# A change to a kernel

A Trainium2 kernel in raw Bass. Each change is traced through the code before it is run; then its result is given, and at the end why.

## The inputs

From the reference program:

~~~python
D_MODEL = 1024
BATCH = 1
SEQ = 512
DEPTH = 2
N_GROUPS = 4
GROUP_WIDTH = D_MODEL // N_GROUPS
D_MIX = N_GROUPS * GROUP_WIDTH
HEAD_DIM = 64
CHUNK = 64
EPS = 1e-6
MASK_VALUE = -1e30
MIN_POS = 1e-30
HA = GROUP_WIDTH // HEAD_DIM
DK_A = HEAD_DIM
DV_A = HEAD_DIM
HB = GROUP_WIDTH // HEAD_DIM
DK_B = HEAD_DIM // 2
DV_B = HEAD_DIM
GLA_GATE_RANK = 16
GLA_GATE_NORMALIZER = 16.0
HC = GROUP_WIDTH // HEAD_DIM
MLA_Q_RANK = 256
MLA_KV_RANK = 128
MLA_NOPE = 64
MLA_ROPE = 32
MLA_V = HEAD_DIM
ROPE_THETA = 10000.0
Q_BLOCK = 128
HD = GROUP_WIDTH // HEAD_DIM
DK_D = HEAD_DIM
DV_D = HEAD_DIM
GDN_CONV = 4
D_FF = 2816
FFN_CONV = 3
IN_SPLITS = (
    HA * DK_A, HA * DK_A, HA * DV_A, HA * DV_A,
    HB * DK_B, HB * DK_B, HB * DV_B, GLA_GATE_RANK, HB * DV_B,
    MLA_Q_RANK, MLA_KV_RANK, MLA_ROPE,
    HD * DK_D, HD * DK_D, HD * DV_D, HD, HD, HD * DV_D,
)
D_IN = sum(IN_SPLITS)
N_A_LAYERS = DEPTH // 2
N_B_LAYERS = DEPTH - N_A_LAYERS
MAIN_W = (3 * D_MODEL) // 4
def setup_inputs(seed=0):
    out = dict(first_inputs(seed))
    for name, value in second_inputs(seed + 1).items():
        if name != "x":
            out[name + "_2"] = value
    return out
def setup_inputs(seed=0):
    import zlib
    import numpy as np
    out = dict(_drawn_inputs(seed))
    spreads = {}
    factors = {'mla_q_norm_g': 2.733,
     'mem_2': 2.969,
     'a_norm_2': 8.0,
     'a_q_norm_2': 8.0,
     'a_k_norm_2': 8.0,
     'a_lambda_q1_2': 8.0,
     'a_lambda_k1_2': 6.183,
     'a_lambda_k2_2': 5.481,
     'a_subln_2': 8.0,
     'kv_norm_2': 8.0,
     'b_norm_2': 8.0,
     'mem_norm_2': 8.0,
     'mem_w_kv_2': 2.918,
     'mem_q_norm_2': 8.0,
     'mem_k_norm_2': 8.0}
    for name, (base, spread) in spreads.items():
        noise = np.random.default_rng([zlib.crc32(name.encode()), seed]).standard_normal(out[name].shape)
        drawn = base * np.exp(spread * noise) if base else spread * noise
        out[name] = jnp.asarray(drawn.astype(out[name].dtype))
    for name, factor in factors.items():
        out[name] = (out[name] * factor).astype(out[name].dtype)
    return out
~~~

## The kernel

This version passes the check below. Parts that the changes do not touch are left out, as marked.

~~~python
import numpy as np
import concourse.bass as bass
from concourse import mybir
from contextlib import ExitStack
F32 = mybir.dt.float32
F32R = mybir.dt.float32r
BF16 = mybir.dt.bfloat16
ACT = mybir.ActivationFunctionType
ALU = mybir.AluOpType
AX = mybir.AxisListType
P = 128
S = 512
D = 1024
KD = D // P
TT = S // P
DEPTH = 2
HEAD = 64
# ... lines 18 to 22 left out
MEM = 256
# ... lines 24 to 28 left out
class Plan:
    def __init__(self):
        self.blocks = []
        self.units = []
        self.first = {}
# ... lines 34 to 100 left out
GATE = 8
# ... lines 102 to 251 left out
class Order:
    def __init__(self, eng, sem):
        self.eng, self.sem, self.count = eng, sem, {}
    def __call__(self, ins, sem=None):
        sem = sem or self.sem
        ins.then_inc(sem, 1)
        self.count[sem.num] = self.count.get(sem.num, 0) + 1
# ... lines 259 to 261 left out
        self.count[sem.num] = self.count.get(sem.num, 0) + 1
class Chain:
    def __init__(self, order):
        self.order, self.last = order, None
# ... lines 266 to 269 left out
    def __call__(self, ins, sem=None):
        sem = sem or self.order.sem
        ins.then_inc(sem, 1)
        count = self.order.count
        count[sem.num] = count.get(sem.num, 0) + 1
# ... lines 275 to 279 left out
class Banks:
    def __init__(self, banks, ready, used):
        self.banks, self.ready, self.used = banks, ready, used
        self.filled = self.taken = 0
# ... lines 284 to 295 left out
class Ring:
    def __init__(self, banks, ready, emptied):
        self.banks, self.ready, self.done = banks, ready, emptied
        self.filled = 0
# ... lines 300 to 311 left out
class Chip:
# ... lines 313 to 320 left out
    def __init__(self, nc, ctx):
        self.nc = nc
        self.w_loaded = [ctx.enter_context(nc.semaphore(f"w_loaded{b}")) for b in range(RING)]
        sems = lambda names, s: {n: ctx.enter_context(nc.semaphore(f"{n}_{s}")) for n in names}
        self.flags, self.spare = sems(self.SIGNALS + self.DELTA_SIGNALS, 0), sems(self.SIGNALS, 1)
        bases = {}
        def sb(name, cols):
            tensor = ctx.enter_context(nc.sbuf_tensor(name, [P, cols], F32))
            bases[name] = nc.sbuf_base - 4 * cols
            return tensor
        self.ring = sb("ring", RING * SLOT_BLOCKS * P)
        self.xT = sb("xT", KD * S)
        self.hT = sb("hT", KD * S)
        self.oT = sb("oT", KD * S)
        self.const = sb("const", CONST_COLS)
        self.small = sb("small", max(SMALL_COLS, SMALL2_COLS))
        self.lbt = sb("lbt", 4 * DEPTH)
        self.lbc = sb("lbc", 4)
        self.arena = sb("arena", ARENA * S)
        self.stat = sb("stat", 64)
        self.eye_b, self.causal_b = (ctx.enter_context(nc.sbuf_tensor(n, [P, P], BF16))[:, :] for n in ("eye_b", "causal_b"))
        self.banks = ctx.enter_context(nc.psum_tensor("banks", [P, 8 * 512], F32))
        self.psum = [self.banks[:, 512 * i:512 * (i + 1)] for i in range(8)]
        rounded = lambda name, n: [nc.alloc_sbuf_tensor_at(f"{name}_r{i}", [P, S], F32R, offset=bases[name] + 4 * S * i)[:, :]
                                   for i in range(n)]
        self.hT_r, self.oT_r, self.arena_r = rounded("hT", KD), rounded("oT", KD), rounded("arena", ARENA)
        same = lambda name: nc.alloc_sbuf_tensor_at(f"{name}_r", [P, CONST[name][1]], F32R, offset=bases["const"] + 4 * CONST[name][0])[:, :]
        self.decay_r, self.eye_r, self.upper_r = same("decay"), same("eye"), same("upper")
# ... lines 349 to 352 left out
    def o(self, k):
        return self.oT[:, k * S:(k + 1) * S]
    def t(self, i, n=1):
        return self.arena[:, i * S:(i + n) * S]
# ... lines 357 to 375 left out
    def sem(self, name):
        return self.flags[name]
# ... lines 378 to 385 left out
class Stream:
    def __init__(self, chip, plan, slot_of):
        self.chip, self.plan, self.slot_of = chip, plan, slot_of
        self.free_after = {i + RING: plan.last_unit_of(i) for i in range(plan.slots - RING)}
# ... lines 390 to 427 left out
class Split:
    def __init__(self, chip, stream, u0, u1, tiles, before=0):
        self.chip, self.stream, self.tiles, self.before = chip, stream, tiles, before
        units = stream.plan.units
        b, end = units[u0][1], units[u1 - 1][1] + units[u1 - 1][2]
        self.chunks, self.chunk_of = [], {}
        while b < end:
            n = min(SPLIT_BLOCKS, end - b, SLOT_BLOCKS - b % SLOT_BLOCKS)
            for i in range(n):
                self.chunk_of[b + i] = (len(self.chunks), i)
            self.chunks.append((b, n))
            b += n
        self.used, inner = [], 0
        for b, n in self.chunks:
            last = max(u for u in range(u0, u1) if units[u][1] < b + n)
            if units[last][1] + units[last][2] == b + n:
                self.used.append((last, "dense_ready", before + last - u0 + 1))
            else:
                inner += 1
                self.used.append((last, "part_used", inner))
        self.hi_made = self.lo_made = 0
# ... lines 449 to 454 left out
    def scalar(self, act, u):
        self.scalar_chunks(act, len(list(self.until(0, u))))
    def vector(self, vec, u):
        self.vector_chunks(vec, len(list(self.until(0, u))))
    def scalar_chunks(self, act, count):
        for c in range(self.hi_made, count):
            b, n = self.chunks[c]
            self.stream.arrived(act, b)
            if c >= len(self.tiles):
                _, sem, count = self.used[c - len(self.tiles)]
                act.wait_ge(self.chip.sem(sem), count)
# ... lines 466 to 468 left out
    def vector_chunks(self, vec, count):
        for c in range(self.lo_made, count):
# ... lines 471 to 492 left out
def split_product_steps(chip, pe, split, u, rhs, each=None):
    _, b0, nk = split.stream.plan.units[u]
    bank = chip.dense.fill(pe)
# ... lines 496 to 512 left out
def product_steps(chip, pe, stream, u, rhs, m=P, each=None):
    _, b0, nk = stream.plan.units[u]
    bank = chip.dense.fill(pe)
# ... lines 516 to 528 left out
def dense_evac(chip, act, ops):
    bank = chip.dense.take(act)
    for i, (func, scale, dst, rows) in enumerate(ops):
        ins = act.activation(dst, bank[rows, :], func, scale=scale)
        if i == len(ops) - 1:
            ins.then_inc(chip.sem("dense_used"), 1)
class Meanwhile:
    def __init__(self, chip, stream, u0, u1, evac, rhs):
        self.chip, self.stream, self.u0, self.u1, self.evac, self.rhs = chip, stream, u0, u1, evac, rhs
        self.made = self.emptied = u0
        self.walk = None
    def steps(self, pe):
# ... lines 541 to 545 left out
    def tensor(self, pe, n=99, blocks=None):
        self.walk = self.walk or self.steps(pe)
        if blocks:
            for _ in range(blocks):
                next(self.walk, None)
            return
        goal = min(self.made + n, self.u1)
        while self.made < goal:
            if next(self.walk, None) is None:
                return
    def scalar(self, act, n=99):
        for u in range(self.emptied, min(self.emptied + n, self.u1)):
            dense_evac(self.chip, act, self.evac[u - self.u0])
            self.emptied = u + 1
# ... lines 560 to 565 stand in the diff
    act.activation(sq[i % 2][:, 0:src.shape[1]], src, ACT.Square).then_inc(chip.sem("sq_ready"), 1)
def norm_sum(chip, pe, i, sq, width=S):
    if i and i % KD == 0:
        pe.wait_ge(chip.sem("rstd_ready"), i // KD)
    pe.wait_ge(chip.sem("sq_ready"), i + 1)
    pe.matmul(chip.psum[NORM_BANK][:, 0:width], chip.c("ones"), sq[i % len(sq)][:, 0:width], start=i % KD == 0,
              stop=i % KD == KD - 1).then_inc(chip.sem("sums_ready"), 1)
def norm_rstd(chip, act, order, n, r, count=KD, size=D, width=S):
    act.wait_ge(chip.sem("sums_ready"), (n + 1) * count)
    order(act.activation(r, chip.psum[NORM_BANK][:, 0:width], ACT.Ln, bias=chip.c("eps"), scale=1.0 / size))
    order(act.activation(r, r, ACT.Exp, scale=-0.5), chip.sem("rstd_ready"))
def rstd(chip, act, order, dst, bank, size, done, bias="eps"):
    order(act.activation(dst, bank, ACT.Ln, bias=chip.c(bias)[0:dst.shape[0]], scale=1.0 / size), chip.sem("t_used"))
    order(act.activation(dst, dst, ACT.Exp, scale=-0.5), done)
X_RSTD = 43
MISC, DR, DC, DZ, DZS = 0, 1, 7, 13, 15
# ... lines 582 to 585 left out
def input_stage(chip, stream, l, small_dram):
# ... lines 587 to 592 left out
    evac += [[(ACT.Copy, 1.0, chip.t(DZ + i), ALL), (ACT.Sigmoid, 1.0, chip.t(DZS + i), ALL)] for i in range(2)]
    raw, cv, sq = ([chip.t(b + i) for i in range(n)] for b, n in ((DR, 6), (DC, 6), (DSQ, 4)))
    hi, lo = chip.o_r, lambda k: chip.t_r(DZS + 2 + k)
    split = Split(chip, stream, u0 + 1, u1, pairs_of(chip.t_r, DZS + 2 + KD, 4), before=1)
    with nc.Block() as block:
# ... lines 598 to 602 left out
        def _(act):
# ... lines 604 to 607 left out
            for i, ops in enumerate(evac):
# ... lines 609 to 611 left out
                if 0 <= i - 2 < 6:
                    act.wait_ge(chip.sem("conv_ready"), i - 1)
                    act.activation(raw[i - 2], cv[i - 2], ACT.Sigmoid).then_inc(chip.sem("sig_ready"), 1)
                if 0 <= i - 3 < 4:
                    act.wait_ge(chip.sem("silu_ready"), i - 2)
                    act.activation(sq[i - 3], cv[i - 3], ACT.Square).then_inc(chip.sem("sq_ready"), 1)
        @block.vector
        def _(vec):
# ... lines 620 to 628 left out
            for i in range(1, len(evac)):
                split.vector(vec, u0 + i)
                if 0 <= i - 2 < 6:
                    n = i - 2
                    w = lambda j: chip.s("conv_d", 4 * n + j)
                    vec.wait_ge(chip.sem("dense_used"), i)
                    v(vec.tensor_scalar(cv[n], raw[n], w(3), None, ALU.mult))
                    for j in range(1, 4):
                        v(vec.scalar_tensor_tensor(cv[n][:, j:], raw[n][:, :S - j], w(3 - j), cv[n][:, j:], ALU.mult, ALU.add),
                          chip.sem("conv_ready") if j == 3 else None)
                if 0 <= i - 3 < 6:
                    vec.wait_ge(chip.sem("sig_ready"), i - 2)
# ... lines 641 to 653 left out
def delta_stage(chip, stream):
# ... lines 655 to 670 left out
    sq = [chip.t(DSQ + i) for i in range(4)]
# ... lines 672 to 699 left out
    with nc.Block() as block:
# ... lines 701 to 870 left out
            pe.wait_ge(chip.sem("q_ready"), 2)
# ... lines 872 to 900 left out
            pe.wait_ge(chip.sem("sq_ready"), 2)
# ... lines 902 to 962 left out
                               ACT.Square).then_inc(chip.sem("sq_ready"), 1)
# ... lines 964 to 968 left out
        def _(vec):
            v = Order(vec, chip.sem("vec_step"))
            tt, stt, ts = vec.tensor_tensor, vec.scalar_tensor_tensor, vec.tensor_scalar
# ... lines 972 to 1045 left out
                free(tt(QE[h], q[h], EB[h], ALU.mult), chip.sem("q_ready"))
# ... lines 1047 to 1088 left out
            vec.wait_ge(chip.sem("sq_ready"), 2)
# ... lines 1090 to 1099 left out
def gla_stage(chip, stream, group, names, evac, work):
# ... lines 1101 to 1141 left out
    with nc.Block() as block:
# ... lines 1143 to 1146 left out
        def _(pe):
# ... lines 1148 to 1182 left out
            pe.wait_ge(chip.sem("q_ready"), 1)
# ... lines 1184 to 1248 left out
            for j in range(nj):
                pe.wait_ge(chip.sem("sq_ready"), j + 1)
                pe.matmul(chip.T.fill(pe), chip.c("blk64"), SQ[j], start=True, stop=True).then_inc(chip.sem("t_ready"), 1)
        @block.scalar
        def _(act):
            a = Order(act, chip.sem("act_step"))
            act.preload_act_table_set(EXP_LN)
            if hgrn:
                act.wait_ge(chip.sem("f_ready"), 2)
                act.activation(F1, F1, ACT.Ln).then_inc(chip.sem("ln_ready"), 1)
                act.activation(F2, F2, ACT.Ln, scale=2.0 ** 60).then_inc(chip.sem("ln_ready"), 1)
            else:
                bank = chip.dense.take(act)
                a(act.activation(F1, bank, ACT.Identity, bias=chip.s("gk_b")), chip.sem("dense_used"))
# ... lines 1263 to 1270 left out
            def exponentials(first, half):
                lv = slice(0, 4) if half == 0 else slice(4, 8)
                for quad in range(2):
                    for z in range(2):
                        bank = chip.T.full(act, first + 2 * quad + z)
                        dst = D[:, lv, 4 * CH * quad:4 * CH * (quad + 1)].rearrange("p l (i z c) -> p l i z c", i=2, z=2)[:, :, :, z, :]
                        act.activation(dst, bank.rearrange("p (i l c) -> p l i c", i=2, l=4), ACT.Exp,
                                       scale=1.0 if hgrn else 1.0 / 16.0).then_inc(chip.sem("t_used"), 1)
# ... lines 1279 to 1283 left out
            for j in range(nj):
                bank = chip.G.full(act, OUT + j)
                act.activation(in_pair(SQ, j), by_pair(bank), ACT.Square).then_inc(chip.sem("sq_ready"), 1)
            for j in range(nj):
                act.activation(R[j], chip.T.full(act, NORM + j), ACT.Ln, bias=chip.c("eps"), scale=1.0 / 64.0).then_inc(chip.sem("t_used"), 1)
                act.wait_ge(chip.sem("t_used"), NORM + j + 1)
                act.activation(R[j], R[j], ACT.Exp, scale=-0.5).then_inc(chip.sem("rstd_ready"), 1)
        @block.vector
        def _(vec):
            v = Order(vec, chip.sem("vec_step"))
            tt, stt, ts = vec.tensor_tensor, vec.scalar_tensor_tensor, vec.tensor_scalar
            free, cut = Chain(v), Chain(v)
            if hgrn:
                lb, one_less = chip.lbc[:, group:group + 1], chip.lbc[:, 2 + group:3 + group]
                v(ts(f, f, one_less, lb, ALU.mult, ALU.add))
# ... lines 1299 to 1302 left out
                v(stt(q, q, HEAD ** -0.5, sig_q, ALU.mult, ALU.mult), chip.sem("q_ready"))
                vec.wait_ge(chip.sem("ln_ready"), 2)
                v(tt(F1, F1, F2, ALU.add), chip.sem("lg_ready"))
            else:
                v.tell(chip.sem("q_ready"))
                vec.wait_ge(chip.sem("y_ready"), 1)
                v(stt(F2, F1, -1.0, F1, ALU.mult, ALU.min), chip.sem("soft_ready"))
                for j in range(nj):
                    free(stt(gate[j], gate[j], chip.s(gain), sig_g[j], ALU.mult, ALU.mult))
                vec.wait_ge(chip.sem("ln_ready"), 1)
                v(stt(F1, F1, 0.0, F2, ALU.min, ALU.subtract), chip.sem("lg_ready"))
# ... lines 1314 to 1316 left out
            def select(j, n, slot, l):
# ... lines 1318 to 1321 left out
                if n == 0:
                    cut(tt(dst, bank, mask, ALU.mult), chip.sem("v_used"))
                else:
                    cut(vec.copy_predicated(dst, mask.bitcast(mybir.dt.int32), bank), chip.sem("v_used") if slot else None)
# ... lines 1326 to 1336 left out
            for h in range(nh):
                free(stt(QM[h], q, chip.c(masks)[:, h:h + 1], D[:, QE], ALU.mult, ALU.mult))
# ... lines 1339 to 1346 left out
            for c in range(NCH - 1):
                at = (c // 2) * CH
                v(stt(STATE[:, chunk(c + 1)], STATE[:, chunk(c)], D[:, QE, (c + 1) * CH - 1:(c + 1) * CH],
                      banks[1 - c % 2][:, at:at + CH], ALU.mult, ALU.add), chip.sem("state_ready"))
# ... lines 1351 to 1364 left out
            for j in range(nj):
                vec.wait_ge(chip.sem("sq_ready"), j + 1)
                v(tt(in_pair(OG, j), by_pair(chip.G.full(vec, OUT + j)), in_pair(gate, j), ALU.mult))
            for j in range(nj):
                vec.wait_ge(chip.sem("rstd_ready"), j + 1)
                v(tt(chip.o(out + j), OG[j], R[j], ALU.mult))
    chip.finish()
class Unit:
# ... lines 1373 to 1378 stand in the diff
        self.scores = Banks(banks, chip.sem("s_ready"), chip.sem("p_ready"))
        wide = max(len(u.pairs) for u in units)
        self.prob = [[chip.t(work + wide * i + j) for j in range(wide)] for i in range(4)]
        n = work + 4 * wide
        self.probT = [chip.t(n), chip.t(n + 1)]
        self.end = n + 2
        assert self.end <= ARENA
        self.stat = stat
        self.lag = 2
        self.sub, n = [], 0
        for u in units:
            self.sub.append(n)
            n += len(u.pairs)
# ... lines 1392 to 1394 left out
    def tensor(self, pe, meanwhile=None):
        chip, n = self.chip, len(self.units)
        evacs = []
        for i in range(n + self.lag + 2):
            if meanwhile:
# ... lines 1400 to 1405 stand in the diff
                    ins = pe.matmul(bank[:, 0:u.keys], q, k, start=True, stop=not masked)
                    if not masked:
                        ins.then_inc(chip.sem("s_ready"), 1)
                for bank in banks if masked else ():
                    pe.matmul(bank[:, u.keys - P:u.keys], chip.eye_b, u.mask, start=False, stop=True).then_inc(chip.sem("s_ready"), 1)
            if 0 <= i - self.lag - 1 < n:
                u = self.units[i - self.lag - 1]
                pe.wait_ge(chip.sem("w_ready"), i - self.lag)
                bank = chip.T.fill(pe)
                for b in range(u.keys // P):
                    ins = pe.transpose(bank[:, b * P:(b + 1) * P], self.prob[(i - self.lag - 1) % 4][0][:, b * P:(b + 1) * P], chip.c("ident"))
                ins.then_inc(chip.sem("t_ready"), 1)
                evacs.append(chip.T.filled)
            if 0 <= i - self.lag - 2 < n:
                u = self.units[i - self.lag - 2]
                if u.first:
                    self.obank = chip.O.fill(pe)
                pe.wait_ge(chip.sem("t_used"), evacs[i - self.lag - 2])
                nb = u.keys // P
                for b in range(nb):
                    ins = pe.matmul(self.obank[u.rows, u.cols], u.values(b), self.probT[(i - self.lag - 2) % 2][:, b * P:(b + 1) * P],
                                    start=b == 0, stop=b == nb - 1)
                if u.last:
                    ins.then_inc(chip.sem("o_ready"), 1)
    def scalar(self, act, a, meanwhile=None):
        chip, n = self.chip, len(self.units)
        front, back = Chain(a), Chain(a)
        for i in range(n + self.lag + 2):
            if meanwhile:
                meanwhile.scalar(act, i)
            alternate(self.exponentials(act, front, i) if i < n else iter(()), self.rest_scalar(act, back, i))
        front.turn()
        back.turn()
    def exponentials(self, act, c, i):
        chip, u = self.chip, self.units[i]
        for j in range(len(u.pairs)):
# ... lines 1442 to 1445 left out
            c(act.activation(self.prob[i % 4][j][:, 0:u.keys], bank[:, 0:u.keys], ACT.Exp, bias=self.col("max", s),
                             scale=-1.0 if self.negated else u.scale, accum_out=self.col("sum", s)), chip.sem("p_ready"))
            yield True
    def rest_scalar(self, act, c, i):
        chip, n = self.chip, len(self.units)
# ... lines 1451 to 1460 left out
    def vector(self, vec, v, meanwhile=None):
        n = len(self.units)
        front, back = Chain(v), Chain(v)
        for i in range(n + self.lag):
            if meanwhile:
                meanwhile.vector(vec, i)
            alternate(self.maxima(vec, front, i) if i < n else iter(()), self.weights(vec, back, i - self.lag) if i >= self.lag else iter(()))
        front.turn()
        back.turn()
    def maxima(self, vec, c, i):
        chip, u = self.chip, self.units[i]
        tt, stt, ts = vec.tensor_tensor, vec.scalar_tensor_tensor, vec.tensor_scalar
        for j in range(len(u.pairs)):
# ... lines 1474 to 1481 left out
            if u.mask is not None:
                c.turn()
                c(tt(bank[:, edge], bank[:, edge], u.mask, ALU.add))
# ... lines 1485 to 1489 left out
            c(ts(self.col("max", s), self.col("inv", s), -u.scale, None, ALU.mult), chip.sem("negm_ready"))
            yield True
    def weights(self, vec, c, i):
        chip, u, w = self.chip, self.units[i], self.prob[i % 4]
        tt, stt, ts = vec.tensor_tensor, vec.scalar_tensor_tensor, vec.tensor_scalar
# ... lines 1495 to 1500 left out
        if len(u.pairs) == 2:
# ... lines 1502 to 1509 left out
            c(stt(p, p, self.col("inv", s), p1, ALU.mult, ALU.subtract), chip.sem("w_ready"))
# ... lines 1511 to 1514 left out
def latent_stage(chip, stream):
# ... lines 1516 to 1525 left out
    TMP, STAT = chip.t(27), chip.t(28)[:, 0:64]
    scale = 96 ** -0.5
    units = []
# ... lines 1529 to 1537 left out
    attn = Attention(chip, units, chip.psum[4:6], 29, STAT)
    paced = lambda **does: Later(range(99)).on(**{n: (lambda job, f=f: f()) for n, f in does.items()})
    with nc.Block() as block:
# ... lines 1541 to 1544 left out
        def _(pe):
            for i in range(3):
                if i != 1:
                    bank = chip.T.fill(pe)
                pe.wait_ge(chip.sem("sq_ready"), i + 1)
# ... lines 1550 to 1552 left out
            for h in range(4):
                product(chip, pe, stream, uq + h, lambda k: cq[k], m=96, each=lambda k: pe.wait_ge(chip.sem("q_ready"), k + 1))
            pe.wait_ge(chip.sem("q_ready"), 3)
# ... lines 1556 to 1572 left out
        def _(act):
            a = Order(act, chip.sem("act_step"))
            act.preload_act_table_set(EXP_LN)
            for i, x in enumerate(cq + [ckv]):
                act.activation(SQ[i], x, ACT.Square).then_inc(chip.sem("sq_ready"), 1)
            rstd(chip, act, a, R[0], chip.T.take(act), 256.0, chip.sem("rstd_ready"))
            rstd(chip, act, a, R[1], chip.T.take(act), 128.0, chip.sem("rstd_ready"))
            for h in range(4):
                a(act.activation(QH[h][0:96, :], chip.dense.take(act)[0:96, :], ACT.Copy), chip.sem("dense_used"))
                a.tell(chip.sem("rope_ready"))
            for h in range(4):
                a(act.activation(KH[h][0:64, :], chip.dense.take(act)[0:64, :], ACT.Copy), chip.sem("dense_used"))
# ... lines 1585 to 1589 left out
                a(act.activation(V_TOK[:, 2 * half:2 * half + 2, :, :], bank, ACT.Copy), chip.sem("dense_used"))
# ... lines 1591 to 1596 left out
                pool.wait_ge(chip.sem("dense_used"), 10 + k + 1)
                p(pool.tensor_tensor(chip.h(k), chip.h(k), part, ALU.add))
        @block.vector
        def _(vec):
            v = Order(vec, chip.sem("vec_step"))
            tt, stt = vec.tensor_tensor, vec.scalar_tensor_tensor
# ... lines 1603 to 1614 left out
            vec.wait_ge(chip.sem("dense_used"), 10)
# ... lines 1616 to 1618 left out
def residual(chip, vec, v, src, gain, r, tmp, done=None):
# ... lines 1620 to 1628 left out
def out_stage(chip, stream):
# ... lines 1630 to 1632 left out
    sq, r = [chip.t(50), chip.t(51)], chip.t(52)
# ... lines 1634 to 1650 left out
                act.wait_ge(chip.sem("dense_used"), k + 1)
# ... lines 1652 to 1661 left out
                v(vec.tensor_tensor(chip.h(k), chip.h(k), chip.dense.take(vec), ALU.add), chip.sem("dense_used"))
# ... lines 1663 to 1665 left out
def glu_stage(chip, stream):
# ... lines 1667 to 1674 left out
    sq, r = gate, conv[0]
    with nc.Block() as block:
# ... lines 1677 to 1704 left out
                        act.wait_ge(chip.sem("prod_ready"), j - 1)
                    split.scalar(act, u0 + 2 * j)
                    a(act.activation(gate[j % 2], chip.dense.take(act), ACT.Copy), chip.sem("dense_used"))
                    a.tell(chip.sem("gate_ready"))
                    split.scalar(act, u0 + 2 * j + 1)
                    a(act.activation(up[j % 2], chip.dense.take(act), ACT.Copy), chip.sem("dense_used"))
# ... lines 1711 to 1715 left out
                    act.wait_ge(chip.sem("prod_ready"), j - 1)
# ... lines 1717 to 1722 left out
                act.activation(chip.h(k), bank, ACT.Copy).then_inc(chip.sem("dense_used"), 1)
# ... lines 1724 to 1729 left out
        def _(vec):
            v = Order(vec, chip.sem("vec_step"))
            stt = vec.scalar_tensor_tensor
# ... lines 1733 to 1745 left out
                    vec.wait_ge(chip.sem("gate_ready"), j + 1)
# ... lines 1747 to 1753 left out
                    v(vec.tensor_tensor(chip.t(LO + j - 1), conv[(j - 1) % 2], up[(j - 1) % 2], ALU.mult), chip.sem("prod_ready"))
# ... lines 1755 to 1759 left out
            vec.wait_ge(chip.sem("dense_used"), 2 * NFF + KD)
            residual(chip, vec, v, chip.h, lambda k: chip.s("post_ffn", k), r, None, chip.sem("res_ready"))
    chip.finish(chip.w_loaded)
LQ, LK, LV, LQM, LG8, LSIG, LKM, LVM, LMEM, LCOS, LSIN, LSPLIT = 0, 6, 12, 18, 20, 28, 30, 31, 32, 36, 37, 46
# ... lines 1764 to 1781 left out
def late_project_stage(chip, stream, kind, layer, small_dram, pos_dram, mem_dram, work):
    nc = chip.nc
    chip.start()
    diff = kind == "diff"
# ... lines 1786 to 1801 left out
    sq = [chip.t(work + i // 2)[:, MEM * (i % 2):MEM * (i % 2 + 1)] for i in range(4)]
# ... lines 1803 to 1807 left out
    with nc.Block() as block:
# ... lines 1809 to 1830 left out
                    product(chip, pe, stream, u, mem, each=lambda k: pe.wait_ge(chip.sem("q_ready"), k + 1))
# ... lines 1832 to 1842 left out
        def _(act):
# ... lines 1844 to 1854 left out
            for u in range(u0, u1):
# ... lines 1856 to 1862 left out
                    act.activation(KM[:, int(n[2]), :], bank[:, 0:MEM], ACT.Copy).then_inc(chip.sem("dense_used"), 1)
                elif n == "mv":
                    bank = chip.dense.take(act).rearrange("p (i c) -> p i c", i=2)
                    act.activation(VM, bank, ACT.Copy).then_inc(chip.sem("dense_used"), 1)
                elif n[0] == "v":
                    empty_values(chip, act, VT, n)
                else:
                    base = LQM if n[:2] == "qm" else LQ if n[0] == "q" else LK
                    scale = HEAD ** -0.5 if not diff and n[0] == "q" and n[:2] != "qm" else 1.0
# ... lines 1872 to 1878 left out
                        act.activation(sq[k % 4], mem(k), ACT.Square).then_inc(chip.sem("sq_ready"), 1)
# ... lines 1880 to 1888 left out
        def _(vec):
            v = Order(vec, chip.sem("vec_step"))
            tt, stt, ts = vec.tensor_tensor, vec.scalar_tensor_tensor, vec.tensor_scalar
# ... lines 1892 to 1926 left out
            def normalise(i):
                gain, _ = gains[i // KD]
                free(stt(operands[i][0], chip.x(i % KD), chip.s(gain, i % KD), r, ALU.mult, ALU.mult), chip.sem("h_ready"))
# ... lines 1930 to 1940 left out
            for j, job in enumerate(jobs):
# ... lines 1942 to 1948 left out
                if j == MEM_AT + KD // 2 + 1:
                    vec.wait_ge(chip.sem("rstd_ready"), 1)
                    for k in range(KD):
                        v(stt(mem(k), mem(k), chip.s("mem_norm", KD * layer + k), rm, ALU.mult, ALU.mult), chip.sem("q_ready"))
# ... lines 1953 to 1959 left out
LAMBDA_INIT = 0.8 - 0.6 * float(np.exp(-0.3 * 0))
def token_major_steps(chip, pe, split, u, h):
    b0, _ = split.stream.plan.units[u][1:]
    banks = [chip.dense.fill(pe), chip.dense.fill(pe)]
# ... lines 1964 to 1980 left out
def empty_values(chip, act, VT, name):
    i, half = int(name[1]), name[-1] == "b"
    bank = chip.dense.take(act).rearrange("p (t c) -> p t c", t=2)
    act.activation(VT[:, 2 * half:2 * half + 2, 256 * i:256 * i + 256], bank, ACT.Copy).then_inc(chip.sem("dense_used"), 1)
class Later:
    def __init__(self, jobs):
        self.jobs, self.next = jobs, 0
    def on(self, **does):
        self.does, self.next = does, 0
# ... lines 1990 to 1994 left out
    def tensor(self, pe, i):
        self.walk("tensor", (i + 1) % 2)
    def scalar(self, act, i):
        self.walk("scalar", (i + 1) % 2)
    def vector(self, vec, i):
        self.walk("vector", (i + 1) % 2)
# ... lines 2001 to 2003 left out
def late_prepare_stage(chip, stream, layer, work):
# ... lines 2005 to 2007 left out
    items = [(chip.t(LKM), chip.s("mem_k", layer))] + [(chip.t(LQM + i), chip.s("mem_q", layer)) for i in range(2)]
    sq, r = [chip.t(work), chip.t(work + 1)], [chip.t(work + 2), chip.t(work + 3)]
    sig = [chip.t(LSIG), chip.t(LSIG + 1)]
# ... lines 2011 to 2014 left out
    SIG_AFTER = GATE // 2
    attn = Attention(chip, memory_units(chip, lambda i: chip.t(LMEM + i)), chip.psum[4:6], work + 2, chip.stat)
    later = Later(jobs[n + 1:])
    with nc.Block() as block:
# ... lines 2019 to 2022 left out
        def _(pe):
            def make(job):
                split_product(chip, pe, split, job[0], h)
            for i in range(n + 1):
                if i < n:
                    bank = chip.T.fill(pe)
                    pe.wait_ge(chip.sem("sq_ready"), i + 1)
                    pe.matmul(bank, chip.c("blk64"), sq[i % 2], start=True, stop=True).then_inc(chip.sem("t_ready"), 1)
# ... lines 2031 to 2033 left out
            attn.tensor(pe, later.on(tensor=make))
# ... lines 2035 to 2037 left out
        def _(act):
            a = Order(act, chip.sem("act_step"))
            def empty(job):
                split.scalar(act, job[-1])
                for u in job:
                    dense_evac(chip, act, [(ACT.Copy, 1.0, chip.t(LG8 + u - u0), ALL)])
                    if (u - u0) % SIG_AFTER == SIG_AFTER - 1:
                        act.wait_ge(chip.sem("dense_used"), u - u0 + 1)
                        for j in range(u - u0 - SIG_AFTER + 1, u - u0 + 1):
                            if j >= 2:
                                act.wait_ge(chip.sem("gate_ready"), j - 1)
                            a(act.activation(sig[j % 2], chip.t(LG8 + j), ACT.Sigmoid), chip.sem("sig_ready"))
                        act.preload_act_table_set(EXP_LN)
            act.preload_act_table_set(EXP_LN)
            split.scalar(act, u0 - 1)
            a(act.activation(sq[0], items[0][0], ACT.Square), chip.sem("sq_ready"))
            for i in range(n):
# ... lines 2055 to 2057 left out
                if i + 1 < n:
                    a(act.activation(sq[(i + 1) % 2], items[i + 1][0], ACT.Square), chip.sem("sq_ready"))
# ... lines 2060 to 2063 left out
            attn.scalar(act, a, later.on(scalar=empty))
# ... lines 2065 to 2067 left out
        def _(vec):
            v = Order(vec, chip.sem("vec_step"))
            tt, stt = vec.tensor_tensor, vec.scalar_tensor_tensor
            def follow(job):
                split.vector(vec, job[-1])
                g = job[0] - u0
                if g % SIG_AFTER == SIG_AFTER - 1:
                    for j in range(g - SIG_AFTER + 1, g + 1):
                        vec.wait_ge(chip.sem("sig_ready"), j + 1)
                        v(tt(chip.t(LG8 + j), chip.t(LG8 + j), sig[j % 2], ALU.mult), chip.sem("gate_ready"))
            split.vector(vec, u0 - 1)
            for i in range(n + 1):
                if i < n:
                    x, g = items[i]
                    vec.wait_ge(chip.sem("rstd_ready"), i + 1)
                    v(stt(x, x, g, r[i % 2], ALU.mult, ALU.mult), chip.sem("kn_ready"))
# ... lines 2084 to 2087 left out
            attn.vector(vec, v, later.on(vector=follow))
# ... lines 2089 to 2091 left out
def memory_units(chip, dst):
    KM = chip.t(LKM).rearrange("p (i m) -> p i m", i=2)
    VM = chip.t(LVM).rearrange("p (i c) -> p i c", i=2)
    units = []
    for h in range(4):
        rows = slice(64 * (h % 2), 64 * (h % 2) + 64)
        for t in range(TT):
            pairs = [(chip.t(LQM + h // 2)[rows, t * P:(t + 1) * P], KM[rows, h // 2, :])]
            units.append(Unit(pairs, MEM, (lambda b, h=h: VM[:, b, h * HEAD:(h + 1) * HEAD]), rows,
                              slice(t * P, (t + 1) * P), first=h % 2 == 0 and t == 0, last=h % 2 == 1 and t == TT - 1,
# ... lines 2102 to 2108 stand in the diff
    units = []
    for h in range(6):
        for t in range(TT):
            keys = (t + 1) * P
            pairs = []
            for c in range(2):
                rows = slice(64 * ((h + c) % 2), 64 * ((h + c) % 2) + 64)
# ... lines 2116 to 2127 stand in the diff
        self.does["scalar"](self.made(i - 1))
    def vector(self, vec, i):
        self.does["vector"](self.made(i - 1))
def diff_stage(chip, stream, layer, work):
    nc = chip.nc
    chip.start()
    u0, u1 = stream.units("v0", f"g{GATE - 1}")
# ... lines 2135 to 2137 left out
    items = [(chip.t(LKM), chip.s("mem_k", layer))] + [(chip.t(LQM + i), neg_m) for i in range(2)]
    items += [(chip.t(LQ + i), neg_q) for i in range(6)] + [(chip.t(LK + i), chip.s("k_g")) for i in range(6)]
    sq, r = [chip.t(work), chip.t(work + 1)], [chip.t(work + 2), chip.t(work + 3)]
    TMP = chip.t(work + 4)
    sig = [chip.t(LSIG), chip.t(LSIG + 1)]
    n = len(items)
    h = parts_of_h(chip, "diff", "b")
# ... lines 2145 to 2151 stand in the diff
    ready_chunks = lambda steps: min(len(split.chunks), v_chunks + 4 + steps // 4)
    with nc.Block() as block:
        @block.sync
        def _(sp):
            stream.loads(sp, u0, u1, split)
        @block.tensor
        def _(pe):
# ... lines 2159 to 2161 left out
            def gates():
                for u in range(ug, u1):
                    yield from split_product_steps(chip, pe, split, u, h)
            def run(walk, count):
                for _ in range(count):
                    next(walk, None)
            v_walk, g_walk = values(), gates()
            for i in range(n + 1):
                if i < n:
                    bank = chip.T.fill(pe)
                    pe.wait_ge(chip.sem("sq_ready"), i + 1)
                    pe.matmul(bank, chip.c("blk64"), sq[i % 2], start=True, stop=True).then_inc(chip.sem("t_ready"), 1)
                    run(v_walk, V_STEPS[i])
                if i >= 4:
                    x, _ = items[i - 1]
# ... lines 2177 to 2185 stand in the diff
            def gates(steps):
                split.scalar_chunks(act, ready_chunks(steps))
# ... lines 2188 to 2204 stand in the diff
                rstd(chip, act, a, r[i % 2], chip.T.take(act), 64.0, chip.sem("rstd_ready"))
                if i + 1 < n:
                    a(act.activation(sq[(i + 1) % 2], items[i + 1][0], ACT.Square), chip.sem("sq_ready"))
                split.scalar_chunks(act, v_made[i] // 2 + 4)
                if i % 5 == 4:
# ... lines 2210 to 2216 stand in the diff
            tt, stt, ts = vec.tensor_tensor, vec.scalar_tensor_tensor, vec.tensor_scalar
            def gates(steps):
# ... lines 2219 to 2228 stand in the diff
            split.vector(vec, u0 - 1)
            for i in range(n + 1):
                if i < n:
                    x, g = items[i]
                    vec.wait_ge(chip.sem("rstd_ready"), i + 1)
                    v(stt(x, x, g, r[i % 2], ALU.mult, ALU.mult), chip.sem("kn_ready"))
                    split.vector_chunks(vec, v_made[i] // 2 + 4)
                if i >= 4:
                    x, _ = items[i - 1]
                    bank = chip.V.take(vec)
                    v(tt(TMP, bank, chip.t(LSIN), ALU.mult), chip.sem("v_used"))
# ... lines 2240 to 2246 stand in the diff
SOFT_TOP = 20.0
def stick_stage(chip, work):
    nc = chip.nc
    chip.start()
# ... lines 2251 to 2259 left out
    with nc.Block() as block:
# ... lines 2261 to 2312 left out
        def _(act):
            act.preload_act_table_set(EXP_LN)
# ... lines 2315 to 2338 left out
        def _(vec):
# ... lines 2340 to 2354 left out
            def rest(s):
                l, before = L[s % 3], L[(s - 1) % 3]
                vec.wait_ge(chip.sem("sum_ready"), s + 1)
                if s % 3 == 0:
                    tt(l[:, :, P:2 * P], l[:, :, P:2 * P], l[:, :, 2 * P:3 * P], ALU.add).then_inc(chip.sem("r_ready"), 1)
                else:
                    tt(l[:, :, P:3 * P], l[:, :, P:3 * P], before[:, :, 0:2 * P], ALU.add).then_inc(chip.sem("r_ready"), 1)
# ... lines 2362 to 2371 left out
def late_out_stage(chip, stream, kind, work, out):
    nc = chip.nc
    chip.start()
    diff = kind == "diff"
    u0, u1 = stream.units("out0", f"out{KD - 1}")
    nn = 6 if diff else 0
    sq = [chip.t(i) for i in (LV + 4, LV + 5, LSIG, LSIG + 1, LCOS, LSIN)]
    heads = [chip.t(i) for i in OUT_DIFF] if diff else [chip.h(i) for i in range(6)] + [chip.t(LMEM), chip.t(LMEM + 1)]
# ... lines 2380 to 2383 left out
    with nc.Block() as block:
        @block.sync
        def _(sp):
            stream.loads(sp, u0, u1, split)
            if diff:
# ... lines 2389 to 2395 left out
        def _(pe):
            for h in range(nn):
                pe.wait_ge(chip.sem("sq_ready"), h + 1)
                pe.matmul(chip.T.fill(pe), chip.c("ones"), sq[h], start=True, stop=True).then_inc(chip.sem("t_ready"), 1)
            for u in range(u0, u1):
                split_product(chip, pe, split, u, lambda k: (hi(k), lo(k)),
                              each=(lambda k: pe.wait_ge(chip.sem("x_lo"), k + 1)) if u == u0 else None)
                if diff and u >= u0 + 2:
                    pe.wait_ge(chip.sem("gate_ready"), u - u0 - 1)
                    pe.matmul(chip.psum[NORM_BANK], chip.c("ones"), xsq[(u - u0) % 2], start=u == u0 + 2, stop=False).then_inc(
                        chip.sem("sums_ready"), 1)
            if diff:
                for k in range(KD - 2, KD):
                    pe.wait_ge(chip.sem("gate_ready"), k + 1)
# ... lines 2410 to 2412 left out
        def _(act):
            a = Order(act, chip.sem("act_step"))
            act.preload_act_table_set(EXP_LN)
            for h in range(nn):
                act.activation(sq[h], heads[h], ACT.Square).then_inc(chip.sem("sq_ready"), 1)
            split.scalar(act, u0 - 1)
            for h in range(KD + 1):
# ... lines 2420 to 2423 left out
                if h >= 1:
                    act.wait_ge(chip.sem("prod_ready"), h)
                    hi_part(chip, act, h - 1, chip.o(h - 1), hi(h - 1))
            def square(k):
# ... lines 2428 to 2430 left out
                act.activation(xsq[k % 2], chip.x(k), ACT.Square).then_inc(chip.sem("gate_ready"), 1)
            for k in range(KD):
                split.scalar(act, u0 + k)
                bank = chip.dense.take(act)
                a(act.activation(chip.h(k), bank, ACT.Copy), chip.sem("dense_used"))
                if diff and k >= 1:
                    square(k - 1)
            if diff:
                square(KD - 1)
                act.wait_ge(chip.sem("sums_ready"), KD)
                a(act.activation(chip.t(X_RSTD), chip.psum[NORM_BANK], ACT.Ln, bias=chip.c("eps"), scale=1.0 / D))
                a(act.activation(chip.t(X_RSTD), chip.t(X_RSTD), ACT.Exp, scale=-0.5))
        @block.vector
        def _(vec):
            v = Order(vec, chip.sem("vec_step"))
            tt, stt = vec.tensor_tensor, vec.scalar_tensor_tensor
            for h in range(KD + 1):
                if h < KD:
                    x = heads[h]
# ... lines 2450 to 2456 stand in the diff
                    split.vector(vec, u0 - 1)
                if h >= 1:
                    lo_part(chip, vec, h - 1, chip.o(h - 1), hi(h - 1), lo(h - 1))
            for k in range(KD + 1):
                if k < KD:
                    split.vector(vec, u0 + k)
                if k >= 1:
                    vec.wait_ge(chip.sem("dense_used"), k)
                    v(tt(chip.x(k - 1), chip.x(k - 1), chip.h(k - 1), ALU.add), chip.sem("res_ready"))
    chip.finish(chip.w_loaded)
def late_layer(chip, kind, layer, small_dram, pos_dram, mem_dram, w_dram, first_slot, out=None):
# ... lines 2468 to 2472 left out
    if kind == "diff":
# ... lines 2474 to 2478 left out
def setup_stage(chip, stream, const_dram, x_dram, lb_dram):
# ... lines 2480 to 2482 left out
    sq = [chip.t(1), chip.t(2)]
    table = chip.lbt[:, :].rearrange("p (l s) -> p l s", l=DEPTH)
    with nc.Block() as block:
# ... lines 2486 to 2499 left out
        def _(act):
            a = Order(act, chip.sem("act_step"))
            act.preload_act_table_set(EXP_LN)
            act.wait_ge(chip.sem("ones_in"), 32)
            act.wait_ge(chip.sem("x_in"), 16)
            for k in range(KD):
                if k == KD // 2:
                    act.wait_ge(chip.sem("x2_in"), 16)
                norm_square(chip, act, k, chip.x(k), sq)
# ... lines 2509 to 2514 left out
            a(act.activation(chip.causal_b, chip.c("causal"), ACT.Copy, scale=-1.0))
# ... lines 2516 to 2518 left out
        def _(pe):
            pe.wait_ge(chip.sem("ones_in"), 32)
            for k in range(KD):
                norm_sum(chip, pe, k, sq)
        @block.vector
        def _(vec):
# ... lines 2525 to 2531 left out
            v(tt(SUM, LB[:, 0:2], LB[:, 2:4], ALU.add))
# ... lines 2533 to 2535 left out
            for l in range(DEPTH):
                v(vec.tensor_scalar(table[:, l, 2:4], table[:, l, 0:2], -1.0, 1.0, ALU.mult, ALU.add))
# ... lines 2538 to 2541 left out
        chip = Chip(nc, ctx)
# ... lines 2543 to 2593 left out
~~~

## The check

Each version is built for the chip and then run in the instruction-level simulator with its race detector on. The run must end, and the outputs must be finite and agree with the reference within bounds. A version can fail by a data race, a semaphore race, a deadlock, NaN or inf, wrong values, a read of memory that it has not written, or a refusal by the build. The simulator fills memory that was never written with NaN and refuses most reads of bytes that still belong to an earlier tile. The race detector takes semaphore waits and drains, with what follows from them, as order. Queue order serves between TensorE's matmuls and transposes, except in the row-tile case below; on another engine it does not order a compute instruction's write after an earlier compute instruction's read, whatever the distance. It also counts as data races, when nothing orders them, two engines on one PSUM bank and 32-partition quadrant, reads included; two matmuls from different row tiles of one tiling mode into one bank and quadrant; and two Pool instructions in which different Q7 cores both read or both write the same 16 partitions, the cores being counted from each operand's start partition. A wait on an engine's compute instruction covers its earlier compute instructions. Most reads of SBUF or PSUM bytes last written under another tensor's name are refused, padding included.

## Change 1, to the kernel above

~~~diff
--- before.py
+++ after.py
@@ -560,6 +560,7 @@
 ALL = slice(0, P)
 NORM_BANK = 7
 EXP_LN = "natural_log_exp_and_others"
+EXP_TANH = "exp_and_others"
 def norm_square(chip, act, i, src, sq):
     if i >= 2:
         act.wait_ge(chip.sem("sums_ready"), i - 1)
@@ -1373,6 +1374,7 @@
     def __init__(self, pairs, keys, values, rows, cols, mask=None, first=False, last=False, dst=None, lam=None, scale=1.0):
         self.pairs, self.keys, self.values, self.rows, self.cols = pairs, keys, values, rows, cols
         self.mask, self.first, self.last, self.dst, self.lam, self.scale = mask, first, last, dst, lam, scale
+        self.needs = ()
 class Attention:
     def __init__(self, chip, units, banks, work, stat, negated=False):
         self.chip, self.units, self.negated = chip, units, negated
@@ -1400,6 +1402,8 @@
                 meanwhile.tensor(pe, i)
             if i < n:
                 u = self.units[i]
+                for name, count in u.needs:
+                    pe.wait_ge(chip.sem(name), count)
                 masked = self.negated and u.mask is not None
                 banks = [self.scores.fill(pe) for _ in u.pairs]
                 for bank, (q, k) in zip(banks, u.pairs):
@@ -2102,7 +2106,7 @@
                               dst=dst(h // 2), scale=HEAD ** -0.5))
     return units
 V_STEPS = (2, 1, 2, 1, 2) * 3
-AHEAD = 6
+AHEAD = 4
 OUT_DIFF = (32, 33, 34, 35, 54, 55, 18, 19)
 def diff_units(chip):
     VT = chip.t(LV, 6).rearrange("p (t c) -> p t c", t=TT)
@@ -2116,12 +2120,13 @@
                 pairs.append((chip.t(LQ + 3 * c + h // 2)[rows, t * P:keys], chip.t(LK + 3 * c + h // 2)[rows, 0:keys]))
             units.append(Unit(pairs, keys, (lambda b, h=h: VT[:, b, h * P:(h + 1) * P]), ALL, slice(t * P, keys), mask=chip.causal_b,
                               first=t == 0, last=t == TT - 1, dst=chip.t(OUT_DIFF[h]), lam=chip.stat[:, 42:43]))
-    return units + memory_units(chip, lambda i: chip.t(OUT_DIFF[6 + i]))
+    units[0].needs = (("q_ready", 12), ("dense_used", 6))
+    return memory_units(chip, lambda i: chip.t(OUT_DIFF[6 + i])) + units
 class Pace:
-    def __init__(self, steps, **does):
-        self.steps, self.does = steps, does
+    def __init__(self, steps, over, **does):
+        self.steps, self.over, self.does = steps, over, does
     def made(self, i):
-        return min(self.steps, AHEAD + 2 * (i + 1))
+        return min(self.steps, AHEAD + (self.steps - AHEAD) * (i + 1) // self.over)
     def tensor(self, pe, i):
         self.does["tensor"](self.made(i) - self.made(i - 1))
     def scalar(self, act, i):
@@ -2145,7 +2150,6 @@
     split = Split(chip, stream, u0, u1, pairs_of(chip.t_r, LSPLIT, 4))
     v_chunks = 3 * 4
     v_made = [sum(V_STEPS[:i]) for i in range(n + 2)]
-    HALF = GATE // 2
     chip.T = Banks(chip.psum[2:3], chip.sem("t_ready"), chip.sem("t_used"))
     chip.O = Banks(chip.psum[6:7], chip.sem("o_ready"), chip.sem("o_used"))
     attn = Attention(chip, diff_units(chip), chip.psum[3:6] + chip.psum[7:8], LCOS, chip.stat, negated=True)
@@ -2177,9 +2181,8 @@
                     pe.wait_ge(chip.sem("kn_ready"), i)
                     pe.matmul(chip.V.fill(pe), chip.c("ropep"), x, start=True, stop=True).then_inc(chip.sem("v_ready"), 1)
             run(g_walk, AHEAD)
-            pe.wait_ge(chip.sem("q_ready"), n - 3)
-            pe.wait_ge(chip.sem("dense_used"), 6)
-            attn.tensor(pe, Pace(GATE * KD, tensor=lambda count: run(g_walk, count)))
+            pe.wait_ge(chip.sem("v_used"), n - 3)
+            attn.tensor(pe, Pace(GATE * KD, len(attn.units) + 1, tensor=lambda count: run(g_walk, count)))
         @block.scalar
         def _(act):
             a = Order(act, chip.sem("act_step"))
@@ -2188,17 +2191,14 @@
                 for g in range(gates.done, steps // KD):
                     dense_evac(chip, act, [(ACT.Copy, 1.0, chip.t(LG8 + g), ALL)])
                     gates.done = g + 1
-                    if g % HALF == HALF - 1:
-                        act.wait_ge(chip.sem("dense_used"), 6 + g + 1)
-                        for j in range(g - HALF + 1, g + 1):
-                            if j >= 2:
-                                act.wait_ge(chip.sem("gate_ready"), j - 1)
-                            a(act.activation(sig[j % 2], chip.t(LG8 + j), ACT.Sigmoid), chip.sem("sig_ready"))
-                        act.preload_act_table_set(EXP_LN)
+                    act.wait_ge(chip.sem("dense_used"), 6 + g + 1)
+                    if g >= 2:
+                        act.wait_ge(chip.sem("gate_ready"), g - 1)
+                    a(act.activation(sig[g % 2], chip.t(LG8 + g), ACT.Tanh, scale=0.5), chip.sem("sig_ready"))
             gates.done = 0
             act.preload_act_table_set(EXP_LN)
+            a(act.activation(sq[0], items[0][0], ACT.Square), chip.sem("sq_ready"))
             split.scalar(act, u0 - 1)
-            a(act.activation(sq[0], items[0][0], ACT.Square), chip.sem("sq_ready"))
             for i in range(n):
                 if i >= 2:
                     act.wait_ge(chip.sem("kn_ready"), i - 1)
@@ -2210,7 +2210,8 @@
                     for half in ("", "b"):
                         empty_values(chip, act, VT, f"v{i // 5}{half}")
             split.scalar_chunks(act, ready_chunks(0))
-            attn.scalar(act, a, Pace(GATE * KD, scalar=gates))
+            act.preload_act_table_set(EXP_TANH)
+            attn.scalar(act, a, Pace(GATE * KD, len(attn.units) + 1, scalar=gates))
         @block.vector
         def _(vec):
             v = Order(vec, chip.sem("vec_step"))
@@ -2219,10 +2220,8 @@
                 split.vector_chunks(vec, ready_chunks(steps))
                 for g in range(gates.done, steps // KD):
                     gates.done = g + 1
-                    if g % HALF == HALF - 1:
-                        for j in range(g - HALF + 1, g + 1):
-                            vec.wait_ge(chip.sem("sig_ready"), j + 1)
-                            v(tt(chip.t(LG8 + j), chip.t(LG8 + j), sig[j % 2], ALU.mult), chip.sem("gate_ready"))
+                    vec.wait_ge(chip.sem("sig_ready"), g + 1)
+                    v(stt(chip.t(LG8 + g), sig[g % 2], 1.0, chip.t(LG8 + g), ALU.add, ALU.mult), chip.sem("gate_ready"))
             gates.done = 0
             v(ts(neg_q, chip.s("q_g"), -HEAD ** -0.5, None, ALU.mult))
             v(ts(neg_m, chip.s("mem_q", layer), -HEAD ** -0.5, None, ALU.mult))
@@ -2240,7 +2239,7 @@
                     v(tt(x, x, chip.t(LCOS), ALU.mult))
                     v(tt(x, x, TMP, ALU.add), chip.sem("q_ready"))
             split.vector_chunks(vec, ready_chunks(0))
-            attn.vector(vec, v, Pace(GATE * KD, vector=gates))
+            attn.vector(vec, v, Pace(GATE * KD, len(attn.units) + 1, vector=gates))
     chip.finish()
 STICK_PARTS = (((2, 0), (3, 256)), ((1, 0),), ((0, 0),))
 STICK_WIDE = (384, 384, 512)
@@ -2450,7 +2449,9 @@
                     if h < nn:
                         vec.wait_ge(chip.sem("rstd_ready"), h + 1)
                         v(stt(x, x, chip.s("subln"), r[h % 2], ALU.mult, ALU.mult), chip.sem("kn_ready"))
-                        v(stt(chip.o(h), x, 1.0 - LAMBDA_INIT, chip.t(LG8 + h), ALU.mult, ALU.mult), chip.sem("prod_ready"))
+                        v(stt(chip.o(h), x, 0.5 * (1.0 - LAMBDA_INIT), chip.t(LG8 + h), ALU.mult, ALU.mult), chip.sem("prod_ready"))
+                    elif diff:
+                        v(stt(chip.o(h), x, 0.5, chip.t(LG8 + h), ALU.mult, ALU.mult), chip.sem("prod_ready"))
                     else:
                         v(tt(chip.o(h), x, chip.t(LG8 + h), ALU.mult), chip.sem("prod_ready"))
                 if h == 1:
~~~

### Trace

Step 1. Hunks in order.
- `EXP_TANH = "exp_and_others"`: a table-set name.
- `self.needs = ()`: a new attribute of `Unit`.
- `Attention.tensor`: PE waits on `u.needs` before a unit's scores.
- `AHEAD` goes from 6 to 4.
- `diff_units`: the 16 memory units now precede the 24 diff units; the first diff unit needs `q_ready` 12 and `dense_used` 6.
- `Pace`: takes `over`, spreading the steps linearly.
- `HALF` is removed.
- PE: waits `v_used` n-3 instead of `q_ready` n-3 and `dense_used` 6.
- Act gates: Tanh per gate tile into `sig`, no batches of four.
- Act start: Square into `sq[0]` moves ahead of `split.scalar`; the tanh set is preloaded before attention.
- Vec gates: `(sig + 1) * z`.
- `late_out_stage`: factors of 0.5 for diff heads and for heads 6 and 7.

Step 2. Counts. `items` holds 1 + 2 + 6 + 6 = 15, so n = 15. The rope branch runs for i = 4..15, which is 12 passes over items 3..14. Each gives one `v_used` (product into TMP) and one `q_ready` (final add). Both thresholds of 12 can be met. The evacuations at i = 4, 9, 14, two each, give `dense_used` 6 before any gate evacuation on the same act stream.

Step 3. Do the early memory scores read finished operands? They read `LQM`, `LQM+1` and `LKM`, which are items 0..2. Vec writes them in place and signals `kn_ready`. PE has passed `kn_ready` 15 at i = 15, which covers all three. `VM` comes from the projection stage, before this block. Closed by `pe.wait_ge(chip.sem("kn_ready"), i)`.

Step 4. Do the diff scores and values read finished operands? The first diff unit is index 16. Its `needs` sit before `self.scores.fill` and the matmuls, so LQ and LK (all 12 ropes) are complete. `dense_used` 6 covers VT, and the value product comes later still. `needs` is set on `units[0]` before the lists are joined, so it lands on a diff unit and not a memory one.

Step 5. PSUM after the weaker wait. Score banks are psum 3, 4, 5, 7 and O is psum 6. Where `chip.V` lies is left out. Whatever its banks are, its reader is the TMP product, and `v_used` 12 means that all twelve reads ended. The remaining rope instructions, `x * LCOS` and `x + TMP`, touch SBUF only. T is bank 2, and its refills go through `chip.T.fill` as before. No bank conflict follows.

Step 6. SBUF overlap: the attention work area starts at `LCOS` = 36, so `prob[0][0]` is t(36), the cosine table, and `prob[0][1]` is t(37), the sine table. With `q_ready` dropped, can act overwrite t(36) while vec still multiplies by it? PE may compute unit 0's scores during that multiply. The exponential, however, takes `bias=self.col("max", s)`, which vec makes in `maxima` with `negm_ready`, after the rope loop in program order. The act-side wait is in the left-out lines 1442 to 1445, but the bias operand depends on it in every unit. A wait on that vec instruction covers its earlier ones, so the last LCOS read is ordered. t(37) is first written in unit 16, later still. TMP, `sq` and `r` lie at the unprinted offset `work`; vec reads of `r` and TMP have the same cover, and PE reads of `sq` precede the T takes by act.

Step 7. Output tiles. Memory results go to t(18) and t(19), which are also the memory queries. t(18) is written after unit 7 (h = 1, t = 3), the last whose scores read it; t(19) after unit 15. A finished O bank implies finished score reads. Diff results go to 32..35, 54, 55, and no gate or unit reads those. O has one bank: fills at units 0, 8, 16, 20 and so on, each through `chip.O.fill`. `first` and `last` stay paired inside each group.

Step 8. Pacing. over = 41, steps = 64. made(-1) = 4, which matches `run(g_walk, AHEAD)`. made(0) = 4 + 60//41 = 5; made(19) = 4 + 1200//41 = 33; made(40) = 64. PE runs i = 0..43 and reaches 64 at 40. Act and vec use made(i-1), so they need i = 41: act has 0..43, and vec has `range(n + lag)` = 0..41. All eight gates are finished on vec exactly at its last trip.

Step 9. Deadlock through split chunks? `ready_chunks(0)` = 16 chunks: 12 for values and 4 for gates, enough for 16 gate steps. Act at trip i makes up to 4 + made(i-1)//4 gate chunks; the reused tiles require gate chunks up to made(i-1)//4, which PE consumed in trip i-1 before its scores. At PE i = 19, 33 steps need 9 gate chunks; act trip 14 has 4 + made(13)//4 = 4 + 24//4 = 10. PE therefore never needs a later act trip.

Step 10. Cycle between act and vec in the gates? For g = 0, made(i-1) ≥ 8 first holds when 60i//41 ≥ 4, i = 3. Act at trip 3 evacuates, waits `dense_used` 7 and issues Tanh. Vec at trip 3 waits `sig_ready` 1; act reaches that after its trip 2, whose exponentials need vec's maxima 2, already issued. For g = 7, both are in trip 41; act waits `gate_ready` 6, that is gates 0..5. Gate 5 needs 48 steps: 60i//41 ≥ 44, i = 31. Vec passed that trip earlier. The older transposes need weights from earlier vec trips. No cycle.

Step 11. Gate hazards. Tanh for g writes `sig[g % 2]` after `gate_ready` g-1, which counts vec's read for g-2. The Tanh read of LG8+g follows its own `dense_used` wait, and vec's in-place write follows `sig_ready` g+1. RAW and WAR are both closed. Two dense banks: gate g+2 begins at step 8(g+2), trips after g was drained.

Step 12. Arithmetic. tanh(z/2) + 1 = 2·sigmoid(z), so the tile holds twice the old gate. Heads 0..5 take 0.5·(1 - LAMBDA_INIT), and heads 6 and 7 enter `elif diff` with 0.5. The stick layer keeps Sigmoid in `late_prepare_stage` and the plain `tt`. The Trainium skill's page "ScalarE: Activation LUTs" lists tanh with exp in `exp_and_others` and copy in every set. `late_out_stage` preloads EXP_LN again. `stt` with a 1.0 immediate and two SBUF tensors from partition 0 is legal.

Step 13. The moved Square: it reads t(LKM) from the earlier stage and writes `sq[0]`; the Split tiles are 46..53. Its waiter is `sq_ready` 1 in PE, and vec rewrites LKM only after `rstd_ready` 1. The `split.scalar` behind it neither feeds it nor guards it.

Step 14. Statistics columns. `self.sub` now starts diff at 16, an even index, so pairs stay aligned for any even ring. The column mapping is left out, so this rests on the generic indexing that both unit kinds share.

Step 15. Weighing. No fault was found. The riskiest access is act's write of t(36) over the cosine table after the weakened PE wait; it is closed by the vec-made maximum signalled with `c(ts(self.col("max", s), ...), chip.sem("negm_ready"))`. Some doubt remains over left-out waits in `exponentials`, `rest_scalar` and the column ring. The forecast is a pass.

Verdict before the run: it passes the check (chance of passing: 86 in 100).

### Result

The version passed the check. It also gave the right result on a Trainium2 chip.

## Why change 1 passed

A near version failed with a data race:

~~~text
PsumBankConflict: PSUM bank conflict (core 0): PE WRITE(banks) and the earlier DVE READ(banks) both use PSUM bank 4, partitions 0-31, and nothing orders them: the earlier instruction is DVE instruction #1489 and engine PE is only synchronized with DVE instructions through #1487.
Prior Instruction I-11012 : DVE TensorTensor wait:S[v_ready_0]>=11 out=[dt.float32@arena_set+21504:[[28672, 128], [1, 512]]] in=[dt.float32@banks_set+2048:[[4096, 128], [1, 512]], dt.float32@arena_set+18944:[[28672, 128], [1, 512]]] op=AluOpType.mult  update:S[v_used_0]++1
[cut]
~~~

From that version to this one:

~~~diff
--- before.py
+++ after.py
@@ -2182,4 +2182,5 @@
                     pe.matmul(chip.V.fill(pe), chip.c("ropep"), x, start=True, stop=True).then_inc(chip.sem("v_ready"), 1)
             run(g_walk, AHEAD)
+            pe.wait_ge(chip.sem("v_used"), n - 3)
             attn.tensor(pe, Pace(GATE * KD, len(attn.units) + 1, tensor=lambda count: run(g_walk, count)))
         @block.scalar
~~~

Memory units now come first, and the `q_ready` wait moved to the first diff unit through `needs`. Between the rope matmuls and the first memory scores, only `pe.wait_ge(chip.sem("v_used"), n - 3)` makes PE wait for the vector engine's last rope reads. With n = 15 it demands 12, one for each pass i = 4..15.

The near version lacks exactly that line. Its message names PE writing PSUM bank 4 against a DVE multiply that waits for `v_ready` 11 and reads offset 2048, which is 4 × 512. That is the TMP product of pass i = 14. The last DVE signal PE had is likely `kn_ready` 15, raised by the `stt` earlier in the same trip. So the rope results share a bank with the scores (`chip.psum[3:6] + chip.psum[7:8]`), and a fresh score ring has no earlier use to wait on.

In the kernel before the change, `q_ready` n - 3 gave the order, because each final add follows its TMP product. The deciding rule is the checker's, shown by the message: two engines on one bank and quadrant need an order. The PSUM page gives the same hazard on the chip as `PSUM_COLLISION`.

The trace in hindsight. The forecast was right. Step 5 decided it: without V's printed banks, it showed that `v_used` 12 covers all twelve reads. Recounted: 12 passes, made(0) = 5, made(19) = 33, made(40) = 64, trips 3, 31 and 41 for the gates. No count is false here. Step 15 quotes the `ts` that multiplies by `-u.scale`, but this stage passes `negated=True` and `neg_q` and `neg_m` already hold that factor, so the signal it relies on likely stands in left-out lines of `maxima`. The closing step ranked t(36) as riskiest, while the near run broke at the rope bank. Steps 6, 9, 11 and 14 leaned on left-out waits, chunk sizes, bank handling and column mapping; the pass settles them for this check, and the right result on the chip agrees.

To carry over. When a wait before a phase is moved to a later unit so that other units start earlier, list each PSUM bank the early units write and find the wait that covers its last reader. A semaphore for finished operands does not cover a bank read that its engine issues after the counted increment.
